# A change to a kernel

A Trainium2 kernel in Tile. Each change is traced through the code before it is run; then its result is given, and at the end why.

## The inputs

From the reference program:

~~~python
D_MODEL = 1024
BATCH = 1
SEQ = 512
DEPTH = 2
GRID_W = 64
CTX_LEN = 256
EPS = 1e-6
CONV_DIM = 512
CONV_WIDTH = 31
MLSTM_HEADS = 4
MLSTM_QK = 64
MLSTM_V = 128
MLSTM_CHUNK = 64
AB_SIZES = (CONV_DIM, CONV_DIM, MLSTM_HEADS * MLSTM_QK, MLSTM_HEADS * MLSTM_QK,
            MLSTM_HEADS * MLSTM_V, MLSTM_HEADS * MLSTM_V, 4 * MLSTM_HEADS)
AB_IN = sum(AB_SIZES)
AB_OUT = CONV_DIM + MLSTM_HEADS * MLSTM_V
MLA_HEADS = 16
MLA_Q_LORA = 512
MLA_KV_LORA = 256
MLA_NOPE = 64
MLA_ROPE = 32
MLA_V = 64
MLA_QK = MLA_NOPE + MLA_ROPE
MLA_IN = MLA_Q_LORA + MLA_KV_LORA + MLA_ROPE
ROPE_BASE = 10000.0
ATTN_BLOCK = 128
FFN_DIM = 2816
FFN_CONV_WIDTH = 3
DA_HEADS = 4
DA_HEAD_DIM = 64
DA_V_DIM = 2 * DA_HEAD_DIM
DA_QK = 2 * DA_HEADS * DA_HEAD_DIM
DA_WIDTH = DA_HEADS * DA_V_DIM
DIL_GROUPS = ((128, 1), (512, 4), (2048, 16))
DB_HEADS = 8
DB_HEAD_DIM = 64
DB_WIDTH = DB_HEADS * DB_HEAD_DIM
N_BRANCH = 2
FFN_HIDDEN = -(-8 * D_MODEL // (3 * 256)) * 256
Q_BLOCK = 128
def setup_inputs(seed=0):
    out = dict(first_inputs(seed))
    for name, value in second_inputs(seed + 1).items():
        if name != "x":
            out[name + "_2"] = value
    return out
def setup_inputs(seed=0):
    import zlib
    import numpy as np
    out = dict(_drawn_inputs(seed))
    spreads = {}
    factors = {'ab_ln_b': 4.162,
     'mla_q_norm': 8.0,
     'mla_q_gain': 8.0,
     'mla_k_gain': 8.0,
     'ffn_conv_b': 4.343}
    for name, (base, spread) in spreads.items():
        noise = np.random.default_rng([zlib.crc32(name.encode()), seed]).standard_normal(out[name].shape)
        drawn = base * np.exp(spread * noise) if base else spread * noise
        out[name] = jnp.asarray(drawn.astype(out[name].dtype))
    for name, factor in factors.items():
        out[name] = (out[name] * factor).astype(out[name].dtype)
    return out
~~~

## The kernel

This version passes the check below. Parts that the changes do not touch are left out, as marked.

~~~python
import math
from contextlib import ExitStack
import numpy as np
import concourse.bass as bass
import concourse.tile as tile
import concourse.bacc as bacc
from concourse import mybir
from concourse.bass_utils import run_bass_kernel_spmd
F32 = mybir.dt.float32
F32R = mybir.dt.float32r
AF = mybir.ActivationFunctionType
ALU = mybir.AluOpType
AX = mybir.AxisListType
PSUM = bass.MemoryType.PSUM
P = 128
D = 1024
KD = 8
T = 512
TC = 256
TA = T + TC
EPS = 1e-6
BIG = -1e30
FF = 2816
NF = 22
PARTS = (4, 4, 4, 4, 3, 3)
WC = 1024
GELU_C = 0.7978845608028654
CONVW = 31
SEQ_B = (1, 0, 5, 4, 3, 2)
_PAR = {}
_off = 0
for _n, _w in (
    ("c", 8), ("c_ctx", 8), ("ada_b0", 48), ("ada_b1", 48), ("gate_bias", 1),
    ("conv_w", 4 * CONVW), ("conv_b", 4), ("ln_g", 4), ("ln_b", 4), ("head_gain", 4),
    ("q_norm", 4), ("kv_norm", 2), ("q_gain", 1), ("k_gain", 1), ("q_rope", 32), ("k_rope", 32),
    ("fcw0", 66), ("fcb0", 22), ("fcw1", 66), ("fcb1", 22),
    ("mix_pre0", 8), ("mix_post0", 8), ("ffn_pre0", 8), ("ffn_post0", 8), ("subln0", 1),
    ("mix_pre1", 8), ("mix_post1", 8), ("ffn_pre1", 8), ("ffn_post1", 8), ("subln1", 1),
):
    _PAR[_n] = (_off, _w)
    _off += _w
NPAR = _off
_CON = {}
_off = 0
for _n, _w in (
    ("I", 128), ("J", 128), ("NI", 128), ("NJ", 128), ("sel", 2), ("mF", 128), ("mB", 128),
    ("mcos", 64), ("msin", 64),
):
    _CON[_n] = (_off, _w)
    _off += _w
NCON = _off
def _consts():
    con = np.zeros((P, NCON), np.float32)
    def put(n, a):
        o, w = _CON[n]
        con[:, o : o + w] = a
    eye = np.eye(P, dtype=np.float32)
    put("I", eye)
    put("J", eye[::-1])
    put("NI", -eye)
    put("NJ", -eye[::-1])
    r = np.arange(P)
    sel = np.zeros((P, 2), np.float32)
    sel[r % 32 == 0, 0] = 1.0
    sel[r % 32 == 1, 1] = 1.0
    put("sel", sel)
    j, i = r[:, None], r[None, :]
    put("mF", np.where(i >= j, 0.0, BIG).astype(np.float32))
    put("mB", np.where(i <= j, 0.0, BIG).astype(np.float32))
    f32 = np.float32
    t = np.arange(T)
    inv = (f32(10000.0) ** (-np.arange(0, 16, 2, dtype=f32) / f32(16))).astype(f32)
    row, col = (t // 64).astype(f32), (t % 64).astype(f32)
    ang = np.concatenate([row[:, None] * inv, col[:, None] * inv], 1)
    put("mcos", np.cos(ang).astype(f32).reshape(4, P, 16).transpose(1, 0, 2).reshape(P, 64))
    put("msin", np.sin(ang).astype(f32).reshape(4, P, 16).transpose(1, 0, 2).reshape(P, 64))
    return con
def _rope2():
    f32 = np.float32
    inv = (f32(1.0) / (f32(10000.0) ** (np.arange(0, 64, 2, dtype=f32) / f32(64)))).astype(f32)
    ang = np.arange(T, dtype=f32)[:, None] * inv[None, :]
    c, s = np.cos(ang).astype(f32).T, np.sin(ang).astype(f32).T
    cc = np.concatenate([c, c, c, c], 0)
    ss = np.concatenate([-s, s, -s, s], 0)
    return np.ascontiguousarray(np.stack([cc, ss], 1))
V0 = (448, 64, 192, 320)
TX = T + 64
def _dilmask():
    m = np.full((P, 4, 512), BIG, np.float32)
    i = np.arange(P)
    tok = [(t + np.arange(P)) % T for t in V0]
    for b in range(4):
        tq = b + 4 * i
        for s in range(4):
            rows = i // 32 == s
            tk = np.concatenate([tok[s], tok[(s + 1) % 4]])
            m[rows, b, :256] = np.where(np.abs(tk[None, :] - tq[:, None]) <= 64, 0.0, BIG)[rows]
        dt = np.abs(i[:, None] - i[None, :])
        m[:, b, 256:384] = np.where(dt <= 64, 0.0, BIG)
        m[:, b, 384:512] = np.where(dt % 4 == 0, 0.0, BIG)
    return m
def _chunks(w, kt, mc):
    k, m = w.shape
    a = w.reshape(k // (P * kt), kt, P, m // mc, mc)
    a = a.transpose(3, 0, 2, 1, 4)
    return np.ascontiguousarray(a).reshape(-1, P, kt * mc)
def _cols(v, n):
    return np.ascontiguousarray(np.asarray(v).reshape(n, P).T)
def host(inputs):
    g = {k: np.asarray(v) for k, v in inputs.items()}
    a = {}
    a["xT"] = np.ascontiguousarray(
        np.concatenate([g["ctx"][0], g["x"][0]], 0).T.reshape(KD, P, TA)
    )
    par = np.zeros((P, NPAR), np.float32)
    def put(n, v):
        o, w = _PAR[n]
        v = np.asarray(v)
        par[: v.shape[0], o : o + w] = v.reshape(v.shape[0], w)
    put("c", _cols(g["c"], 8))
    put("c_ctx", _cols(g["c_ctx"], 8))
    for l in range(2):
        put(f"ada_b{l}", _cols(g["ada_b"][l], 48))
        put(f"fcw{l}", g["ffn_conv_w"][l].reshape(3, NF, P).transpose(2, 1, 0))
        put(f"fcb{l}", _cols(g["ffn_conv_b"][l], NF))
        put(f"mix_pre{l}", _cols(g["norm_mix_pre_2"][l], 8))
        put(f"mix_post{l}", _cols(g["norm_mix_post_2"][l], 8))
        put(f"ffn_pre{l}", _cols(g["norm_ffn_pre_2"][l], 8))
        put(f"ffn_post{l}", _cols(g["norm_ffn_post_2"][l], 8))
        put(f"subln{l}", _cols(g["subln_g_2"][l], 1))
    put("gate_bias", g["ab_gate_bias"][0].reshape(16, 1))
    put("conv_w", g["ab_conv_w"][0].reshape(CONVW, 4, P).transpose(2, 1, 0))
    put("conv_b", _cols(g["ab_conv_b"][0], 4))
    put("ln_g", _cols(g["ab_ln_g"][0], 4))
    put("ln_b", _cols(g["ab_ln_b"][0], 4))
    put("head_gain", _cols(g["ab_head_gain"][0], 4))
    put("q_norm", _cols(g["mla_q_norm"][0], 4))
    put("kv_norm", _cols(g["mla_kv_norm"][0], 2))
    rp = np.concatenate([np.arange(0, 32, 2), np.arange(1, 32, 2)])
    for n in ("q", "k"):
        v = g[f"mla_{n}_gain"][0]
        put(f"{n}_gain", np.concatenate([v[:64], np.ones(32, np.float32)]).reshape(96, 1))
        put(f"{n}_rope", np.broadcast_to(v[64:][rp].reshape(1, 32), (P, 32)))
# ... lines 144 to 180 left out
    for l in range(2):
# ... lines 182 to 184 left out
        vs = [w[:, 1024:1536]]
        qs = []
        for gi in range(3):
            b = 1536 * (gi + 1)
            qs.append(w[:, b : b + 512].reshape(D, 4, P))
            qs.append(w[:, b + 512 : b + 1024].reshape(D, 4, P))
            vs.append(w[:, b + 1024 : b + 1536])
        a[f"d_v{l}"] = _chunks(np.concatenate(vs, 1), 2, 512)
        a[f"l_qk{l}"] = _chunks(np.stack(qs, 2).reshape(D, 3072), 8, P)
        gt = w[:, 6144:].reshape(D, 2, 8, P).transpose(0, 2, 1, 3).reshape(D, 2048)
        a[f"d_gt{l}"] = _chunks(gt, 8, P)
# ... lines 196 to 198 left out
class Prog:
    def __init__(self, tc, I, dbg=None):
        self.tc, self.nc, self.I = tc, tc.nc, I
        self.dbg = dbg
        self.cnt = 0
    def par(self, n, lo=0, hi=None, rows=P):
        o, w = _PAR[n]
        return self.par_t[:rows, o + lo : o + (w if hi is None else hi)]
    def con(self, n):
        o, w = _CON[n]
        return self.con_t[:, o : o + w]
    def dump(self, name, aps):
        if self.dbg is None or name not in self.dbg:
            return
        for i, ap in enumerate(aps):
            c = 0
            for q in ap if isinstance(ap, list) else [ap]:
                self.nc.sync.dma_start(self.dbg[name][i][:, c : c + q.shape[1]], q)
                c += q.shape[1]
    def small(self, shape, name, dtype=F32):
        self.cnt += 1
        return self.sm.tile(shape, dtype, name=f"{name}_{self.cnt}", tag=name)
    def ps(self, tag="mm"):
        self.cnt += 1
        return self.psp.tile([P, 512], F32, name=f"ps_{tag}_{self.cnt}", tag=tag)
    def tl(self, pool, shape, tag, dtype=F32, bufs=None):
        self.cnt += 1
        return pool.tile(shape, dtype, name=f"{tag}_{self.cnt}", tag=tag, bufs=bufs)
    def raw(self, src, n=WC):
        t = self.tl(self.wp, [P, WC], "raw")
        self.nc.sync.dma_start(t[:, :n], src)
        return t
    def weights(self, src, n=WC):
        r = self.raw(src, n)
        h = self.tl(self.wp, [P, WC], "whi", F32R)
        l = self.tl(self.wp, [P, WC], "wlo", F32R)
        self.nc.scalar.copy(h[:, :n], r[:, :n])
        self.nc.vector.tensor_tensor(l[:, :n], r[:, :n], h[:, :n].bitcast(F32), ALU.subtract)
        return h, l
    def split(self, hi, lo, src, scale=None, bias=None):
        nc = self.nc
        if bias is not None:
            nc.scalar.activation(hi, src, AF.Identity, bias=bias)
            nc.vector.scalar_tensor_tensor(lo, src, bias, hi.bitcast(F32), ALU.add, ALU.subtract)
        elif scale is not None:
            nc.scalar.activation(hi, src, AF.Copy, scale=scale)
            nc.vector.scalar_tensor_tensor(lo, src, scale, hi.bitcast(F32), ALU.mult, ALU.subtract)
        else:
            nc.scalar.copy(hi, src)
            nc.vector.tensor_tensor(lo, src, hi.bitcast(F32), ALU.subtract)
    def mm3(self, out, a, b, first, last):
        mm = self.nc.tensor.matmul
        mm(out, a[0], b[0], start=first, stop=False)
        mm(out, a[0], b[1], start=False, stop=False)
        mm(out, a[1], b[0], start=False, stop=last)
    def fm(self, wts, rhs, segs, m=P, tag="mm"):
        mm = self.nc.tensor.matmul
        outs = [self.ps(tag) for _ in segs]
        n = len(wts)
        for k, (wh, wl, c) in enumerate(wts):
            xh, xl = rhs[k]
            for (w, x, f, s) in (
                (wh, xh, k == 0, False), (wh, xl, False, False), (wl, xh, False, k == n - 1)
            ):
                for o, (lo, hi) in zip(outs, segs):
                    mm(o[:m, : hi - lo], w[:, c : c + m], x[:, lo:hi], start=f, stop=s)
        return outs
    def tm(self, lhss, wts, n, tags=("mm",) * 5 + ("st",)):
        mm = self.nc.tensor.matmul
        outs = [self.ps(t) for _, t in zip(lhss, tags)]
        for k, (wh, wl, c) in enumerate(wts):
            ws = slice(c, c + n)
            for o, lhs in zip(outs, lhss):
                ah, al = lhs[k]
                mm(o[:, :n], ah, wh[:, ws], start=(k == 0), stop=False)
                mm(o[:, :n], ah, wl[:, ws], start=False, stop=False)
                mm(o[:, :n], al, wh[:, ws], start=False, stop=(k == len(wts) - 1))
        return outs
    def rstd(self, blocks, dim, eps, name, src=None):
        nc = self.nc
        n = len(blocks)
        st = self.ps("st")
        for i, b in enumerate(blocks):
            for p0, c in b if isinstance(b, list) else [(0, b)]:
                nc.tensor.matmul(
                    st[p0 : p0 + c.shape[1], i : i + 1], c, self.ones[: c.shape[0], 0:1], start=True, stop=True
                )
        return self.rstd_of(st[:, :n], n, dim, eps, name)
    def rstd_of(self, ss, n, dim, eps, name):
        nc = self.nc
        v = self.small([P, n], "rv_" + name)
        nc.vector.tensor_scalar(v, ss, 1.0 / dim, eps, ALU.mult, ALU.add)
        r = self.small([P, n], "rs_" + name)
        nc.gpsimd.tensor_tensor(r, v, self.nhalf[:, :n], ALU.pow)
        return r
    def over(self, cols, out, mat="I"):
        for i, c in enumerate(cols):
            self.nc.tensor.matmul(
                out[:, i * P : (i + 1) * P], c.to_broadcast([P, P]), self.con(mat), start=True, stop=True
            )
        return out
    def xs(self, k, a, b):
        return self.xl[k][:, a - TC : b - TC] if a >= TC else self.xc[k][:, a:b]
    def silu_c(self):
        nc = self.nc
        th = self.small([P, 16], "cth")
        cs = self.par_t[:, _PAR["c"][0] : _PAR["c"][0] + 16]
        nc.scalar.activation(th, cs, AF.Tanh, scale=0.5)
        s = self.small([P, 16], "csl")
        nc.vector.scalar_tensor_tensor(s, th, 1.0, cs, ALU.add, ALU.mult)
        nc.vector.memset(self.sc, 0.0)
        for i in range(2):
            nc.vector.tensor_scalar_mul(self.sc[:, :, i : i + 1], s[:, 8 * i : 8 * i + 8].unsqueeze(2), 0.5)
    def ada(self, layer, ch):
        nc = self.nc
        ps = self.ps("ad")
        for kg in range(4):
# ... lines 316 to 323 left out
            if kg < 3:
                yield
        row = self.tl(self.adp, [P, 512], "adarow")
        nc.scalar.copy(row, ps)
# ... lines 328 to 337 left out
        if ch in (2, 3, 8, 9):
            nc.vector.tensor_scalar_add(mod[:, 4 * ch : 4 * ch + 4, :], mod[:, 4 * ch : 4 * ch + 4, :], 1.0)
        yield
    def side(self, n=1):
        for _ in range(n):
            next(self.side_work, None)
    def m(self, layer, s, d, i):
        return self.mod[layer][:, 8 * s + d, i : i + 1]
# ... lines 346 to 357 left out
        Rl = self.ps("st")
# ... lines 359 to 362 left out
            Rc = self.ps("st")
# ... lines 364 to 372 left out
    SEG = [(TC, TA), (0, TC)]
    def fmk(self, src, rhs, segs, n=KD):
        wh, wl = self.weights(src, n * P)
        return self.fm([(wh, wl, P * k) for k in range(n)], rhs, segs)
    def mixer0(self, hs):
        nc, tc, I = self.nc, self.tc, self.I
        SEG = self.SEG
        with tc.tile_pool(name="m0hm", bufs=1) as hmp:
            hm = [hmp.tile([P, TA], F32, name=f"hm{h}") for h in range(4)]
            with tc.tile_pool(name="m0a", bufs=1) as mp, tc.tile_pool(name="m0t", bufs=2) as tp:
# ... lines 383 to 391 left out
                for i in range(4):
                    t = mp.tile([P, TA], F32, name=f"qk{i}")
                    for o, (a, b) in zip(self.fmk(I["ab_fm"][i], hs, SEG), SEG):
                        nc.scalar.activation(t[:, a:b], o[:, : b - a], AF.Copy, scale=1.0 if i < 2 else 0.125)
                    qk.append(t)
                    self.side(2)
                wv = [self.weights(I["ab_v"][i]) for i in range(4)]
                os = self.tm(
# ... lines 400 to 403 left out
                for tb, o in enumerate(os):
                    t = mp.tile([P, 4, 129], F32, name=f"v1_{tb}")
# ... lines 406 to 410 left out
            with tc.tile_pool(name="m0b", bufs=1) as mp, tc.tile_pool(name="m0c", bufs=2) as tp:
                cw = mp.tile([P, 4 * CONVW], F32, name="cw")
# ... lines 413 to 415 left out
                for j in range(4):
# ... lines 417 to 420 left out
                    hl = [mp.tile([P, TA], F32R, name=f"mx{j}{i}") for i in range(2)]
                    self.split(hl[0], hl[1], th, scale=0.5)
                    mix[1].append(hl)
                mix[0] = [[self.tl(self.hp, [P, TA], "h", F32R) for _ in range(2)] for _ in range(4)]
                self.conv_norm(tp, accs, mix[0])
                mix = mix[0] + mix[1]
                self.dump("mix", [t.bitcast(F32) for hl in mix for t in hl])
                for d in range(KD):
                    for o, (a, b), i in zip(self.fmk(I["ab_o"][d], mix, SEG), SEG, (0, 1)):
# ... lines 430 to 432 left out
    def conv31(self, mp, tp, j, hs, cw):
        nc = self.nc
        self.side(2)
        SEG = self.SEG
        L = TA + 15
# ... lines 438 to 448 left out
        acc = mp.tile([P, L], F32, name=f"conv{j}")
# ... lines 450 to 465 left out
    def conv_norm(self, tp, accs, mix):
        nc = self.nc
        L = TA + 15
# ... lines 469 to 473 left out
        st = self.ps("st")
# ... lines 475 to 478 left out
        def both(cols):
            l, c = self.ps("st"), self.ps("st")
            self.over([cols[:, 2 + i : 3 + i] for i in range(4)], l)
            self.over([cols[:, i : i + 1] for i in range(2)], c)
            return ((TC, TA, TC + 15, l), (0, TC, 0, c))
        R = both(mu)
# ... lines 485 to 494 left out
        R = both(rs)
# ... lines 496 to 507 left out
    def gates0(self, mp, tp, G16):
        nc = self.nc
        pt = self.ps("st")
        for tb in range(6):
            nc.tensor.transpose(pt[:, 16 * tb : 16 * tb + 16], G16[:, tb * P : tb * P + P], self.con("I")[:16, :16])
        gt = mp.tile([P, 6, 2, 2, 4], F32, name="gt")
        nc.scalar.copy(gt.rearrange("p t d x h -> p (t d x h)"), pt[:, :96])
        f = mp.tile([P, 6, 2, 4], F32, name="g_f")
        z = mp.tile([P, 48], F32, name="g_z")
        e = mp.tile([P, 48], F32, name="g_e")
        z2 = mp.tile([P, 48], F32, name="g_z2")
        p = mp.tile([P, 48], F32, name="g_p")
# ... lines 520 to 533 left out
        LI = self.tl(tp, [P, TA], "S768", bufs=4)[:36]
        LF = self.tl(tp, [P, TA], "S768", bufs=4)[:36]
# ... lines 536 to 538 left out
                o = self.ps("st")
                for i in range((b - a) // P):
                    sb = s0 + i
                    nc.tensor.matmul(o[0:4, i * P : i * P + P], src(sb, 0), self.con("I"), start=True, stop=True)
# ... lines 543 to 550 left out
        F_ = self.tl(tp, [P, TA], "GB")[:36]
# ... lines 552 to 555 left out
        T3 = mp.tile([P, 3, 6, 36], F32, name="g_T3")
        for xi, src in enumerate((LI, LF, F_)):
            o = self.ps("st")
            for sb in range(6):
                nc.tensor.transpose(o[:, 36 * sb : 36 * sb + 36], src[:, sb * P : sb * P + P], self.con("I")[:36, :36])
            nc.scalar.copy(T3[:, xi].rearrange("p t c -> p (t c)"), o[:, :216])
        o = self.ps("st")
        ov = o[:, :72].rearrange("p (x t h) -> p x t h", x=3, t=6)
        nc.tensor.matmul(ov, self.con("J"), T3[:, :, :, 32:36], start=True, stop=True)
        TB = mp.tile([P, 3, 6, 4], F32, name="g_TB")
        nc.scalar.copy(TB.rearrange("p x t h -> p (x t h)"), o[:, :72])
        FLO = mp.tile([P, 6, 2, 4], F32, name="g_FLO")
# ... lines 568 to 570 left out
        def gcol(d, h, tb):
            return T3[:, 0, tb, h : h + 1] if d == 0 else TB[:, 0, SEQ_B[tb], h : h + 1]
        def Gcol(d, h, tb):
            return T3[:, 1, tb, h : h + 1] if d == 0 else T3[:, 1, SEQ_B[tb], 32 + h : 33 + h]
        return gcol, Gcol, FLO
    def mlstm(self, tp, q, k_, v1, gate, hm):
        nc = self.nc
        gcol, Gcol, FLO = gate
        for h in range(4):
            self.side(4)
            r0 = 64 * (h % 2)
            qh, kh = q[h // 2][r0 : r0 + 64], k_[h // 2][r0 : r0 + 64]
            S = {}
            GB = []
            for d in range(2):
                l, c = self.ps("st"), self.ps("st")
# ... lines 587 to 649 left out
                            start=(n == 0), stop=(n == len(js) - 1),
                        )
                    pn.append(o)
                    nc.vector.tensor_copy(den[:, d : d + 1], o[:, 128:129])
                nc.vector.scalar_tensor_tensor(rd, den, -1.0, den, ALU.mult, ALU.max)
                nc.vector.tensor_tensor(rd, rd, FLO[:, ib, :, h], ALU.max)
                nc.vector.reciprocal(rd, rd)
                nc.vector.tensor_scalar_mul(hs[:, ib, :], pn[0][:, :128], rd[:, 0:1])
                nc.vector.scalar_tensor_tensor(hs[:, ib, :], pn[1][:, :128], rd[:, 1:2], hs[:, ib, :], ALU.mult, ALU.add)
                sq = self.tl(tp, [P, P], "hsq")
                nc.scalar.activation(sq, hs[:, ib, :], AF.Square, accum_out=ss[:, ib : ib + 1])
            rs = self.rstd_of(ss, 6, 128, EPS, "l6")
            nc.vector.tensor_tensor(hs, hs, rs.unsqueeze(2).to_broadcast([P, 6, P]), ALU.mult)
            for a, b in ((0, TC), (TC, TA)):
                pt = self.ps("st")
                for i in range((b - a) // P):
                    nc.tensor.transpose(pt[:, i * P : i * P + P], hs[:, a // P + i, :], self.con("I"))
                nc.vector.tensor_scalar_mul(hm[h][:, a:b], pt[:, : b - a], self.par("head_gain", h, h + 1))
    def conv_ffn(self, layer, hs, ctx):
        nc, tc, I = self.nc, self.tc, self.I
        segs = self.SEG if ctx else self.SEG[:1]
        lo = 0 if ctx else TC
        W = TA - lo
        with tc.tile_pool(name=f"f{layer}", bufs=1) as fp:
            j0 = 0
            pend = None
            dn = 0
            for pi, kt in enumerate(PARTS):
                hid = []
                for j in range(j0, j0 + kt):
                    hid.append(self.ffn_pair(fp, layer, j, hs, segs, lo, W))
                    self.side(2)
                j0 += kt
                if pend is not None:
                    self.ffn_down(layer, *pend, segs, lo)
                pend = (pi, hid, dn)
                dn += kt * P * D
            self.ffn_down(layer, *pend, segs, lo)
    def ffn_pair(self, fp, layer, j, hs, segs, lo, W):
        nc = self.nc
        og = self.fmk(self.I[f"fup{layer}"][2 * j], hs, segs)
        ov = self.fmk(self.I[f"fup{layer}"][2 * j + 1], hs, segs)
        w = [self.par(f"fcw{layer}", 3 * j + i, 3 * j + i + 1) for i in range(3)]
        y = self.tl(fp, [P, W], "fy")
        for (a, b), o in zip(segs, og):
            a, b, n = a - lo, b - lo, b - a
            nc.scalar.activation(
                y[:, a:b], o[:, :n], AF.Identity, scale=w[1], bias=self.par(f"fcb{layer}", j, j + 1)
            )
            nc.vector.scalar_tensor_tensor(y[:, a + 1 : b], o[:, : n - 1], w[0], y[:, a + 1 : b], ALU.mult, ALU.add)
            nc.vector.scalar_tensor_tensor(y[:, a : b - 1], o[:, 1:n], w[2], y[:, a : b - 1], ALU.mult, ALU.add)
        t = self.tl(fp, [P, W], "ft")
        nc.scalar.activation(t, y, AF.Square, scale=math.sqrt(0.044715))
        nc.vector.scalar_tensor_tensor(t, t, 1.0, y, ALU.add, ALU.mult)
        nc.scalar.activation(t, t, AF.Tanh, scale=GELU_C)
        nc.vector.scalar_tensor_tensor(t, t, 1.0, y, ALU.add, ALU.mult)
        for (a, b), o in zip(segs, ov):
            a, b, n = a - lo, b - lo, b - a
            nc.vector.scalar_tensor_tensor(t[:, a:b], t[:, a:b], 0.5, o[:, :n], ALU.mult, ALU.mult)
        hl = (self.tl(fp, [P, W], "hid", F32R, bufs=16), self.tl(fp, [P, W], "hid", F32R, bufs=16))
        self.split(hl[0], hl[1], t)
        return hl
    def ffn_down(self, layer, pi, hid, off, segs, lo):
        nc = self.nc
        kt = len(hid)
        n = kt * 256
        segs = [(a - lo, b - lo) for a, b in segs]
        for m2 in range(4):
            src = self.I[f"fdn{layer}"][off + m2 * P * n : off + (m2 + 1) * P * n].rearrange("(p c) -> p c", p=P)
            wh, wl = self.weights(src, n)
            self.side()
            for mi in range(2):
                d = 2 * m2 + mi
                os = self.fm([(wh, wl, 256 * k + P * mi) for k in range(kt)], hid, segs)
                for o, (a, b), i in zip(os, segs, (0, 1)):
                    xs = self.xs(d, lo + a, lo + b)
                    nc.vector.scalar_tensor_tensor(xs, o[:, : b - a], self.m(layer, 5, d, i), xs, ALU.mult, ALU.add)
    def mixer1a(self, mp, hs):
        nc, tc, I = self.nc, self.tc, self.I
        SEG = self.SEG
        if True:
            cq = [[mp.tile([P, T], F32R, name=f"cq{k}{i}") for i in range(2)] for k in range(4)]
            ckv = [[mp.tile([P, TA], F32R, name=f"ckv{k}{i}") for i in range(2)] for k in range(2)]
            KR = mp.tile([P, 6, 32], F32, name="KR")
            krs = mp.tile([P, 6], F32, name="krs")
            with tc.tile_pool(name="m1t", bufs=2) as tp, self.psums(5, 3):
                acc = self.tl(tp, [P, TA], "sqa")
                for k in range(2):
                    s = acc if k == 0 else self.tl(tp, [P, TA], "sqt")
                    for o, (a, b) in zip(self.fmk(I["m_ckv"][k], hs, SEG), SEG):
                        self.split(ckv[k][0][:, a:b], ckv[k][1][:, a:b], o[:, : b - a], scale=self.par("kv_norm", k, k + 1))
                        nc.scalar.activation(s[:, a:b], o[:, : b - a], AF.Square)
                nc.gpsimd.tensor_tensor(acc, acc, s, ALU.add)
                rc = self.rstd([acc[:, i * P : i * P + P] for i in range(6)], 256, EPS, "rc")
                wh, wl = self.weights(I["m_kr"][0], 256)
                kr = self.tl(tp, [32, TA], "kr")
                for o, (a, b) in zip(self.fm([(wh, wl, 32 * k) for k in range(KD)], hs, SEG, m=32), SEG):
                    nc.scalar.copy(kr[:, a:b], o[:32, : b - a])
                pt = self.ps("st")
                for tb in range(6):
                    nc.tensor.transpose(pt[:, 32 * tb : 32 * tb + 32], kr[:, tb * P : tb * P + P], self.con("I")[:32, :32])
                k0 = self.tl(tp, [P, 6, 32], "k0")
                nc.scalar.copy(k0.rearrange("p t c -> p (t c)"), pt[:, :192])
                ksq = self.tl(tp, [P, 6, 32], "ksq")
                nc.vector.tensor_tensor(ksq, k0, k0, ALU.mult)
                nc.vector.tensor_reduce(krs, ksq, AX.X, ALU.add)
                tabs = {}
                for n in ("q", "k"):
                    tb_ = mp.tile([P, 4, 4, 16], F32, name=f"rt_{n}")
                    g = self.par(f"{n}_rope")
                    for i, (cs, lo) in enumerate((("mcos", 0), ("msin", 16), ("msin", 0), ("mcos", 16))):
                        nc.vector.tensor_tensor(
                            tb_[:, i], self.con(cs).rearrange("p (t c) -> p t c", t=4),
                            g[:, lo : lo + 16].unsqueeze(1).to_broadcast([P, 4, 16]), ALU.mult,
                        )
                    tabs[n] = tb_
                nc.vector.tensor_tensor(KR[:, 0:2], k0[:, 0:2], self.par("k_rope").unsqueeze(1).to_broadcast([P, 2, 32]), ALU.mult)
                tk = tabs["k"]
                t1 = self.tl(tp, [P, 4, 16], "t1")
                for o, i, j, op in ((0, 0, 1, ALU.subtract), (16, 2, 3, ALU.add)):
                    nc.vector.tensor_tensor(KR[:, 2:6, o : o + 16], k0[:, 2:6, 0:16], tk[:, i], ALU.mult)
                    nc.vector.tensor_tensor(t1, k0[:, 2:6, 16:32], tk[:, j], ALU.mult)
                    nc.vector.tensor_tensor(KR[:, 2:6, o : o + 16], KR[:, 2:6, o : o + 16], t1, op)
                acc = self.tl(tp, [P, TA], "sqa")
                for k in range(4):
                    (o,) = self.fmk(I["m_cq"][k], hs, SEG[:1])
                    self.split(cq[k][0], cq[k][1], o, scale=self.par("q_norm", k, k + 1))
                    if k == 0:
                        nc.scalar.activation(acc[:, :T], o, AF.Square)
                    else:
                        s = self.tl(tp, [P, TA], "sqt")
                        nc.scalar.activation(s[:, :T], o, AF.Square)
                        nc.gpsimd.tensor_tensor(acc[:, :T], acc[:, :T], s[:, :T], ALU.add)
                rq = self.rstd([acc[:, i * P : i * P + P] for i in range(4)], 512, EPS, "rq")
            self.lat = (cq, ckv, KR, krs, rc, rq, tabs)
    def mixer1b(self):
        nc, tc, I = self.nc, self.tc, self.I
        cq, ckv, KR, krs, rc, rq, tabs = self.lat
        if True:
            with tc.tile_pool(name="m1b", bufs=2) as tp, self.psums(2, 2, 2):
                for qd in range(4):
                    K, V = self.mla_kv(tp, qd, ckv, rc, KR, krs)
                    Q, qs = self.mla_q(tp, qd, cq, rq, tabs["q"])
                    ohl = [self.mla_pair(tp, K, V, Q, qs, 2 * i) for i in range(2)]
                    for mg in range(2):
                        w = self.weights(I["m_o"][mg * 4 + qd])
                        for di in range(4):
                            d = 4 * mg + di
                            (o,) = self.fm([(w[0], w[1], 512 * k + P * di) for k in range(2)], ohl, [(0, T)])
                            xs = self.xs(d, TC, TA)
                            nc.vector.scalar_tensor_tensor(xs, o, self.m(1, 2, d, 0), xs, ALU.mult, ALU.add)
    def mla_kv(self, tp, qd, ckv, rc, KR, krs):
        nc = self.nc
        w = self.weights(self.I["m_ukv"][qd])
        Ks, Vs = [], []
        for tb in range(6):
            sl = slice(tb * P, tb * P + P)
            (o,) = self.tm([[(c[0][:, sl], c[1][:, sl]) for c in ckv]], [(w[0], w[1], 512 * k) for k in range(2)], 512)
            v = self.tl(tp, [P, 256], "V", bufs=12)
            nc.scalar.activation(v, o[:, 256:512], AF.Copy, scale=rc[:, tb : tb + 1])
            k = self.tl(tp, [P, 4, 96], "K", bufs=12)
            nc.vector.tensor_scalar_mul(
                k[:, :, 0:64], o[:, 0:256].rearrange("p (h c) -> p h c", h=4), rc[:, tb : tb + 1]
            )
            sq = self.tl(tp, [P, 4, 96], "qsq")
            nc.scalar.activation(sq[:, :, 0:64], k[:, :, 0:64], AF.Square)
            ss = self.small([P, 4], "kss")
            nc.vector.tensor_reduce(ss, sq[:, :, 0:64], AX.X, ALU.add)
            nc.vector.tensor_scalar(ss, ss, krs[:, tb : tb + 1], 1.0, ALU.add, ALU.mult)
            rk = self.rstd_of(ss, 4, 96, EPS, "k4")
            nc.vector.tensor_tensor(k[:, :, 0:64], k[:, :, 0:64], rk.unsqueeze(2).to_broadcast([P, 4, 64]), ALU.mult)
            nc.vector.tensor_tensor(
                k[:, :, 64:96], KR[:, tb].unsqueeze(1).to_broadcast([P, 4, 32]),
                rk.unsqueeze(2).to_broadcast([P, 4, 32]), ALU.mult,
            )
            Ks.append(k)
            Vs.append(v)
        return Ks, Vs
    def mla_q(self, tp, qd, cq, rq, tab):
        nc = self.nc
        ws = [self.weights(self.I["m_uq"][qd * 2 + i], 768) for i in range(2)]
        Qs, scs = [], []
        for tb in range(4):
            sl = slice(tb * P, tb * P + P)
            (o,) = self.tm(
                [[(c[0][:, sl], c[1][:, sl]) for c in cq]],
                [(ws[k // 2][0], ws[k // 2][1], 384 * (k % 2)) for k in range(4)], 384,
            )
            q = self.tl(tp, [P, 4, 96], "Q", bufs=8)
            nc.scalar.activation(q.rearrange("p h c -> p (h c)"), o[:, :384], AF.Copy, scale=rq[:, tb : tb + 1])
            sq = self.tl(tp, [P, 4, 96], "qsq")
            nc.scalar.activation(sq, q, AF.Square)
            ss = self.small([P, 4], "kss")
            nc.vector.tensor_reduce(ss, sq, AX.X, ALU.add)
            r = self.rstd_of(ss, 4, 96, EPS, "k4")
            sc = self.tl(self.sm, [P, 2, 4], "qsc", bufs=8)
            nc.vector.tensor_scalar_mul(sc[:, 0], r, 96.0 ** -0.5)
            nc.vector.tensor_scalar_mul(sc[:, 1], r, -(96.0 ** -0.5))
            t = self.tl(tp, [P, 4, 4, 16], "rot")
            r1, r2 = q[:, :, 64:80], q[:, :, 80:96]
            for i, src in enumerate((r1, r2, r1, r2)):
                nc.gpsimd.tensor_tensor(t[:, i], src, tab[:, i, tb].unsqueeze(1).to_broadcast([P, 4, 16]), ALU.mult)
            nc.vector.tensor_tensor(r1, t[:, 0], t[:, 1], ALU.subtract)
            nc.vector.tensor_tensor(r2, t[:, 2], t[:, 3], ALU.add)
            Qs.append(q)
            scs.append(sc)
        return Qs, scs
    def mla_pair(self, tp, K, V, Q, qs, h0):
        nc = self.nc
        ident = self.con("I")
        kT, qT = [], []
        for h in (h0, h0 + 1):
            kt = self.tl(tp, [96, TA], "kT", bufs=4)
            for a, n in ((0, 4), (4, 2)):
                pt = self.ps("st")
                for i in range(n):
                    nc.tensor.transpose(pt[:96, i * P : i * P + P], K[a + i][:, h, :], ident)
                dst, src = kt[:, a * P : (a + n) * P], pt[:96, : n * P]
                if a == 0:
                    nc.scalar.activation(dst, src, AF.Copy, scale=self.par("k_gain", rows=96))
                else:
                    nc.vector.tensor_scalar_mul(dst, src, self.par("k_gain", rows=96))
            qt = self.tl(tp, [96, T], "qT", bufs=4)
            pt = self.ps("st")
            for i in range(4):
                nc.tensor.transpose(pt[:96, i * P : i * P + P], Q[i][:, h, :], ident)
            nc.scalar.activation(qt, pt[:96], AF.Copy, scale=self.par("q_gain", rows=96))
            kT.append(kt)
            qT.append(qt)
        hl = [self.tl(tp, [P, T], "mo", F32R, bufs=6) for _ in range(2)]
        for g in range(2):
            pTs = []
            for i, h in enumerate((h0, h0 + 1)):
                pT = self.tl(tp, [P, 6, 256], "pT", bufs=3)
                pTs.append(pT)
                for qi in range(2):
                    qb = 2 * g + qi
                    s = self.psp.two()
                    for c in range(2):
                        nc.tensor.matmul(
                            s[:, c, :384], qT[i][:, qb * P : qb * P + P], kT[i][:, c * 384 : c * 384 + 384],
                            start=True, stop=True,
                        )
                    mx = self.small([P, 1], "mx")
                    nc.vector.tensor_reduce(mx, s[:, :, :384], AX.XY, ALU.max)
                    nb = self.small([P, 1], "nb")
                    nc.vector.tensor_tensor(nb, mx, qs[qb][:, 1, h : h + 1], ALU.mult)
                    p = self.tl(tp, [P, TA], "p", bufs=4)
                    sm = self.small([P, 1], "sm")
                    nc.scalar.activation(
                        p.rearrange("p (c n) -> p c n", c=2), s[:, :, :384], AF.Exp, bias=nb,
                        scale=qs[qb][:, 0, h : h + 1], accum_out=sm,
                    )
                    rs = self.small([P, 1], "rsm")
                    nc.vector.reciprocal(rs, sm)
                    nc.vector.tensor_scalar_mul(p, p, rs)
                    for a, n in ((0, 4), (4, 2)):
                        pt = self.ps("st")
                        for j in range(n):
                            nc.tensor.transpose(pt[:, j * P : j * P + P], p[:, (a + j) * P : (a + j + 1) * P], ident)
                        dst = pT[:, a : a + n, qi * P : qi * P + P]
                        src = pt[:, : n * P].rearrange("p (k q) -> p k q", k=n)
                        if (a == 0) == (qi == 0):
                            nc.vector.tensor_copy(dst, src)
                        else:
                            nc.scalar.copy(dst, src)
            o = self.ps()[:, :256]
            for kb in range(6):
                for i, h in enumerate((h0, h0 + 1)):
                    nc.tensor.matmul(
                        o[64 * i : 64 * i + 64], V[kb][:, 64 * h : 64 * h + 64],
                        pTs[i][:, kb, :], start=(kb == 0), stop=(kb == 5),
                    )
            qs_ = slice(g * 256, g * 256 + 256)
            self.split(hl[0][:, qs_], hl[1][:, qs_], o)
        return hl
    def prenorm(self, tp, x, g, xg, atag="nacc", stag="nsq", wrap=False):
        nc = self.nc
        acc = self.tl(tp, [P, T], atag, bufs=self.NB[atag])
        for k in range(KD):
            self.split(xg[k][0][:, :T], xg[k][1][:, :T], x[k], scale=self.par(g, k, k + 1))
            if wrap:
                for t in xg[k]:
                    nc.gpsimd.tensor_copy(t[:, T:TX], t[:, :64])
            if k == 0:
                nc.scalar.activation(acc, x[k], AF.Square)
            else:
                s = self.tl(tp, [P, T], stag, bufs=self.NB[stag])
                nc.scalar.activation(s, x[k], AF.Square)
                nc.gpsimd.tensor_tensor(acc, acc, s, ALU.add)
        return acc
    NB = {"nacc": 1, "nsq": 2, "rsw": 3, "p": 4}
    def postnorm(self, x, y, acc, g):
        nc = self.nc
        r = self.rstd([acc[:, i * P : i * P + P] for i in range(4)], D, EPS, "x4")
        R = self.ps("st")
        self.over([r[:, i : i + 1] for i in range(4)], R)
        for k in range(KD):
            nc.vector.scalar_tensor_tensor(y[k], y[k], self.par(g, k, k + 1), R, ALU.mult, ALU.mult)
            nc.vector.tensor_tensor(x[k], x[k], y[k], ALU.add)
    def rope(self, ap, ps):
        nc = self.nc
        out = self.tl(ap, [P, T], "qk", bufs=self.QK)
        nc.scalar.copy(out, ps)
        sw = self.tl(ap, [P, T], "rsw", bufs=3)
        for a in (0, 64):
            nc.scalar.dma_start(sw[a : a + 32], out[a + 32 : a + 64])
            nc.scalar.dma_start(sw[a + 32 : a + 64], out[a : a + 32])
        nc.vector.tensor_tensor(out, out, self.CR, ALU.mult)
        nc.gpsimd.tensor_tensor(sw, sw, self.SR, ALU.mult)
        nc.vector.tensor_tensor(out, out, sw, ALU.add)
        return out
    QK = 11
    def mixer2(self, l, x):
        nc, tc, I = self.nc, self.tc, self.I
        with tc.tile_pool(name=f"ma{l}", bufs=2) as ap:
            xg = [[self.tl(self.xgp, [P, TX], "xg", F32R) for _ in range(2)] for _ in range(KD)]
            tab = ap.tile([P, 2, T], F32, name="rope2", bufs=1)
            nc.sync.dma_start(tab, I["rope2"])
            acc = self.prenorm(ap, x, f"mix_pre{l}", xg, "rsw", "p", True)
            av = acc.rearrange("p (i b) -> p i b", b=4)
            r = self.rstd(
                [acc[:, i * P : i * P + P] for i in range(4)] + [av[:, :, b] for b in range(4)]
                + [[(0, acc[:, 448:]), (64, acc[:, :64])]] + [acc[:, t : t + P] for t in V0[1:]], D, EPS, "x12",
            )
            Rp = self.ps("st")
            self.over([r[:, i : i + 1] for i in range(4)], Rp)
            R = ap.tile([P, T], F32, name="R", bufs=1)
            nc.scalar.copy(R, Rp)
            nc.vector.tensor_tensor(tab, tab, R.unsqueeze(1).to_broadcast([P, 2, T]), ALU.mult)
            self.CR, self.SR = tab[:, 0], tab[:, 1]
            dm = ap.tile([P, 4, T], F32, name="dmask", bufs=1)
            nc.sync.dma_start(dm, I["dmask"])
            lam = self.lam(ap, l)
            of = [self.tl(ap, [P, T], "of", bufs=8) for _ in range(8)]
            nat = [lambda a, b=b: a[:, b * P : b * P + P] for b in range(4)]
            cls = [lambda a, b=b: a[:, b:T:4] for b in range(4)]
            win = [lambda a, t=t: a[:, t : t + P] for t in V0]
            va = self.values(ap, l, 0, xg, nat, r, 0)
            for h in range(4):
                self.diff_head(ap, l, h, xg, va, lam, of[h])
            vs = [self.values(ap, l, 1, xg, win, r, 8)]
            vs += [self.values(ap, l, i, xg, cls, r, 4) for i in (2, 3)]
            for hp in range(4):
                self.dil_pair(ap, l, hp, xg, vs, dm, of[4 + hp])
            mg = self.merge(ap, l, xg, R, of)
            ys = []
            acc = self.tl(ap, [P, T], "rsw", bufs=3)
            for d in range(KD):
                (o,) = self.fmk(I[f"d_wo{l}"][d], mg, [(0, T)])
                y = self.tl(ap, [P, T], "v", bufs=12)
                nc.scalar.copy(y, o)
                ys.append(y)
                if d == 0:
                    nc.scalar.activation(acc, o, AF.Square)
                else:
                    s = self.tl(ap, [P, T], "p", bufs=4)
                    nc.scalar.activation(s, o, AF.Square)
                    nc.gpsimd.tensor_tensor(acc, acc, s, ALU.add)
            self.postnorm(x, ys, acc, f"mix_post{l}")
    def merge(self, ap, l, xg, R, of):
        nc, I = self.nc, self.I
        o2 = []
        for k in range(8):
            tags = ("v", 12) if k < 6 else ("qk", self.QK)
            hl = [self.tl(ap, [P, T], tags[0], F32R, bufs=tags[1]) for _ in range(2)]
            self.split(hl[0], hl[1], of[k])
            o2.append(hl)
        lows = [self.tl(ap, [P, 4, T], "pT", F32R) for _ in range(2)]
        def gates(d):
            out = []
            for i in range(2):
                (gq,) = self.fmk(I[f"d_gt{l}"][2 * d + i], xg, [(0, T)])
                gt = self.tl(ap, [P, T], "qk", bufs=self.QK)
                nc.vector.tensor_tensor(gt, gq, R, ALU.mult)
                nc.scalar.activation(gt, gt, AF.Tanh, scale=0.5)
                out.append(gt)
            return out
        mg = []
        todo = [gates(d) for d in range(3)]
        for d in range(KD):
# ... lines 1031 to 1035 left out
            nc.gpsimd.tensor_tensor(gts[0], gts[0], gts[1], ALU.add)
            hl = [self.tl(ap, [P, T], "of", F32R, bufs=8), lows[d // 4][:, d % 4]]
            self.split(hl[0], hl[1], gts[0], scale=0.5)
            mg.append(hl)
            if d + 3 < KD:
                todo.append(gates(d + 3))
# ... lines 1042 to 1058 left out
        mm = nc.tensor.matmul
# ... lines 1060 to 1079 left out
    def diff_head(self, ap, l, h, xg, va, lam, of):
# ... lines 1081 to 1092 left out
                s = self.ps("st")
# ... lines 1094 to 1107 left out
            pt = self.ps("st")
# ... lines 1109 to 1119 left out
        R = self.ps("st")
# ... lines 1121 to 1137 left out
                s = self.ps("st")
# ... lines 1139 to 1159 left out
                pt = self.ps("st")
# ... lines 1161 to 1167 left out
        mm = nc.tensor.matmul
# ... lines 1169 to 1184 left out
    def ffn2(self, l, x):
        nc, tc, I = self.nc, self.tc, self.I
        with tc.tile_pool(name=f"sf{l}", bufs=1) as fp, tc.tile_pool(name=f"st{l}", bufs=2) as tp:
# ... lines 1188 to 1190 left out
            Rp = self.ps("st")
            self.over([r[:, i : i + 1] for i in range(4)], Rp)
            R = fp.tile([P, T], F32, name="fR")
            nc.scalar.copy(R, Rp)
            ys = [fp.tile([P, T], F32, name=f"fy{k}") for k in range(KD)]
            acc = self.tl(tp, [P, T], "nacc", bufs=1)
            def pair(j):
# ... lines 1198 to 1205 left out
                nc.vector.scalar_tensor_tensor(gs, gs, 0.5, th, ALU.mult, ALU.mult)
                hl = [self.tl(tp, [P, T], "hid", F32R, bufs=16) for _ in range(2)]
                self.split(hl[0], hl[1], gs)
                return hl
            def down(pi, hid, off):
                kt = len(hid)
# ... lines 1212 to 1240 left out
    def psums(self, mm, st, two=0, **more):
        return Psums(self, dict(mm=mm, st=st, two=two, **more))
    def run(self, out, stop=None):
        nc, tc, I = self.nc, self.tc, self.I
        self.NPOOL = 10
        self.stop = stop
        with (
            tc.tile_pool(name="cons", bufs=1) as cp,
            tc.tile_pool(name="small", bufs=4) as self.sm,
            tc.tile_pool(name="w", bufs=3) as self.wp,
        ):
            self.par_t = cp.tile([P, NPAR], F32, name="par")
            self.con_t = cp.tile([P, NCON], F32, name="con")
            nc.sync.dma_start(self.par_t, I["par"])
            nc.sync.dma_start(self.con_t, I["con"])
            self.ones = cp.tile([P, 1], F32, name="ones")
            nc.vector.memset(self.ones, 1.0)
            self.nhalf = cp.tile([P, 64], F32, name="nhalf")
            nc.vector.memset(self.nhalf, -0.5)
            self.sc = cp.tile([P, 8, 32], F32, name="sc")
            self.mod = [cp.tile([P, 48, 2], F32, name=f"mod{l}") for l in range(2)]
            self.silu_c()
            self.side_work = (s for l in range(2) for ch in range(12) for s in self.ada(l, ch))
            with tc.tile_pool(name="xl", bufs=1) as xp, ExitStack() as late:
                self.xl = [xp.tile([P, T], F32, name=f"xl{k}") for k in range(KD)]
# ... lines 1266 to 1269 left out
                self.xgp = late.enter_context(tc.tile_pool(name="xg", bufs=16))
# ... lines 1271 to 1279 left out
    def block1(self):
        nc, tc, I = self.nc, self.tc, self.I
        def both():
            return [[c, t] for c, t in zip(self.xc, self.xl)]
        def norm(layer, s, ctx=True):
            h = [[self.tl(self.hp, [P, TA], "h", F32R) for _ in range(2)] for _ in range(KD)]
            with tc.tile_pool(name=f"n{layer}{s}", bufs=2) as tp:
                self.modulated(tp, layer, s, h, ctx)
            return h
        with (
            tc.tile_pool(name="xc", bufs=1) as xp, tc.tile_pool(name="ad", bufs=1) as self.adp,
            tc.tile_pool(name="h1", bufs=16) as self.hp,
        ):
            self.xc = [xp.tile([P, TC], F32, name=f"xc{k}") for k in range(KD)]
# ... lines 1294 to 1296 left out
            with self.psums(5, 2, ad=1):
                self.side(16)
                h = norm(0, 0)
                self.dump("h0", [t.bitcast(F32) for hl in h for t in hl])
                self.mixer0(h)
                self.dump("x0", both())
# ... lines 1303 to 1310 left out
            self.mixer1a(m1.enter_context(tc.tile_pool(name="m1", bufs=1, side="right")), h)
# ... lines 1312 to 1316 left out
        with tc.tile_pool(name="h2", bufs=16) as self.hp, self.psums(5, 2, ad=1):
            self.conv_ffn(1, norm(1, 3, False), False)
        return True
class Psums:
    def __init__(self, prog, n):
        self.prog, self.n, self.cnt = prog, n, 0
        self.pools = {}
    def __enter__(self):
        self.cms = []
        for k, n in self.n.items():
            if n:
                self.prog.cnt += 1
                cm = self.prog.tc.tile_pool(name=f"ps{k}{self.prog.cnt}", bufs=n, space=PSUM)
                self.pools[k] = cm.__enter__()
                self.cms.append(cm)
        self.before = getattr(self.prog, "psp", None)
        self.prog.psp = self
        return self
    def __exit__(self, *e):
        for cm in reversed(self.cms):
            cm.__exit__(*e)
        self.prog.psp = self.before
    def tile(self, shape, dt, name, tag):
        return self.pools[tag].tile(shape, dt, name=name, tag=tag)
    def two(self):
        self.prog.cnt += 1
        return self.pools["two"].tile([P, 2, 512], F32, name=f"two_{self.prog.cnt}", tag="two")
def kernel(**inputs):
    arrays = host(inputs)
    nc = bacc.Bacc("TRN2", target_bir_lowering=False, num_devices=1)
    ins = {k: nc.dram_tensor("in_" + k, list(v.shape), F32, kind="ExternalInput").ap() for k, v in arrays.items()}
    out = nc.dram_tensor("out_0_dram", [KD, P, T], F32, kind="ExternalOutput").ap()
    with tile.TileContext(nc) as tc:
        Prog(tc, ins).run(out)
    r = run_bass_kernel_spmd(nc, [{"in_" + k: v for k, v in arrays.items()}], core_ids=[0])
    y = np.asarray(r.results[0]["out_0_dram"]).reshape(D, T)
    return np.ascontiguousarray(y.T).reshape(1, T, D)
~~~

## The check

Each version is built for the chip and then run in the instruction-level simulator with its race detector on. The run must end, and the outputs must be finite and agree with the reference within bounds. A version can fail by a data race, a semaphore race, a deadlock, NaN or inf, wrong values, a read of memory that it has not written, or a refusal by the build. The simulator fills memory that was never written with NaN and refuses most reads of bytes that still belong to an earlier tile. Tile gives a tile its slot at its first write; tiles of one tag take their slots in the order in which the code first writes them, while other ready work may be reordered; a deadlock over slots is found when the kernel is built.

## Change 1, to the kernel above

~~~diff
--- before.py
+++ after.py
@@ -1,5 +1,6 @@
 import math
 from contextlib import ExitStack
+from itertools import chain
 import numpy as np
 import concourse.bass as bass
 import concourse.tile as tile
@@ -787,10 +788,12 @@
         cq, ckv, KR, krs, rc, rq, tabs = self.lat
         if True:
             with tc.tile_pool(name="m1b", bufs=2) as tp, self.psums(2, 2, 2):
-                for qd in range(4):
-                    K, V = self.mla_kv(tp, qd, ckv, rc, KR, krs)
-                    Q, qs = self.mla_q(tp, qd, cq, rq, tabs["q"])
-                    ohl = [self.mla_pair(tp, K, V, Q, qs, 2 * i) for i in range(2)]
+                new = {}
+                def make(qd):
+                    new[qd] = ([], [], [], [])
+                    yield from self.mla_q(tp, qd, cq, rq, tabs["q"], *new[qd][2:])
+                    yield from self.mla_kv(tp, qd, ckv, rc, KR, krs, *new[qd][:2])
+                def out(qd, ohl):
                     for mg in range(2):
                         w = self.weights(I["m_o"][mg * 4 + qd])
                         for di in range(4):
@@ -798,10 +801,21 @@
                             (o,) = self.fm([(w[0], w[1], 512 * k + P * di) for k in range(2)], ohl, [(0, T)])
                             xs = self.xs(d, TC, TA)
                             nc.vector.scalar_tensor_tensor(xs, o, self.m(1, 2, d, 0), xs, ALU.mult, ALU.add)
-    def mla_kv(self, tp, qd, ckv, rc, KR, krs):
+                            yield
+                for _ in make(0):
+                    pass
+                left = iter(())
+                for qd in range(4):
+                    K, V, Q, qs = new.pop(qd)
+                    self.side_work = chain(make(qd + 1) if qd < 3 else (), left)
+                    ohl = [self.mla_pair(tp, K, V, Q, qs, 2 * i) for i in range(2)]
+                    self.side(99)
+                    left = out(qd, ohl)
+                for _ in left:
+                    pass
+    def mla_kv(self, tp, qd, ckv, rc, KR, krs, Ks, Vs):
         nc = self.nc
         w = self.weights(self.I["m_ukv"][qd])
-        Ks, Vs = [], []
         for tb in range(6):
             sl = slice(tb * P, tb * P + P)
             (o,) = self.tm([[(c[0][:, sl], c[1][:, sl]) for c in ckv]], [(w[0], w[1], 512 * k) for k in range(2)], 512)
@@ -824,11 +838,10 @@
             )
             Ks.append(k)
             Vs.append(v)
-        return Ks, Vs
-    def mla_q(self, tp, qd, cq, rq, tab):
+            yield
+    def mla_q(self, tp, qd, cq, rq, tab, Qs, scs):
         nc = self.nc
         ws = [self.weights(self.I["m_uq"][qd * 2 + i], 768) for i in range(2)]
-        Qs, scs = [], []
         for tb in range(4):
             sl = slice(tb * P, tb * P + P)
             (o,) = self.tm(
@@ -853,7 +866,7 @@
             nc.vector.tensor_tensor(r2, t[:, 2], t[:, 3], ALU.add)
             Qs.append(q)
             scs.append(sc)
-        return Qs, scs
+            yield
     def mla_pair(self, tp, K, V, Q, qs, h0):
         nc = self.nc
         ident = self.con("I")
@@ -885,6 +898,7 @@
                 for qi in range(2):
                     qb = 2 * g + qi
                     s = self.psp.two()
+                    self.side()
                     for c in range(2):
                         nc.tensor.matmul(
                             s[:, c, :384], qT[i][:, qb * P : qb * P + P], kT[i][:, c * 384 : c * 384 + 384],
~~~

### Trace

1. The diff, hunk by hunk.
   - Import: adds `chain`.
   - `mixer1b`: production of Q/K/V becomes generator `make(qd)`; the output projection becomes generator `out(qd, ohl)`. `self.side_work` is replaced by `chain(make(qd + 1) ..., left)`. Touches tags `Q`, `K`, `V`, `qsc`, `mo`, PSUM tags `mm`, `st`, `two`, and the weight tags `raw`, `whi`, `wlo`.
   - `mla_kv`, `mla_q`: results are appended to lists passed in, with one `yield` per `tb`.
   - `mla_pair`: one `self.side()` after `s = self.psp.two()`, before the score matmuls.

2. Is unfinished `ada` work lost when `self.side_work` is overwritten? `ada` yields three times for `kg < 3` and once at the end: 4 steps × 12 `ch` × 2 layers = 96. Visible calls before `mixer1b`: 16 in `block1`, 8 in the qk loop, 8 in `conv31`, 16 in `mlstm`, and in layer 0's `conv_ffn`, whose call is among the left-out lines, 22×2 + 6×4 = 68. The sum is 116, above 96. Parts of `ada` and `block1` are left out, but the printed counts exhaust the generator, so nothing is lost. Later `self.side(...)` calls meet an exhausted chain and `next(..., None)` returns None.

3. Are the lists complete before they are read? For qd=0, `for _ in make(0)` runs everything. For qd=1, `new.pop(1)` follows qd=0's `self.side(99)`, which drains `make(1)`. Each entry is complete: 6 K, 6 V, 4 Q, 4 `qsc`. The tuple `([], [], [], [])` passes `[2:]` to `mla_q` and `[:2]` to `mla_kv`, which matches `K, V, Q, qs`. This closes.

4. Do two generations of Q/K/V fit? `K` and `V` have `bufs=12` and 6 tiles per qd, so two generations give 12. `Q` and `qsc` have 8 and 4 per qd, so 8. `make(2)` runs inside qd=1's pairs, when generation 0's readers have all been emitted, so its slots come free. These tags hold exactly what is needed.

5. Trips of the side work, qd=1. `mla_pair` has g × i × qi = 2×2×2 = 8 calls of `self.side()`, so 16 per qd. `make(2)` has 4 + 6 = 10 yields, so sides 1–10 go to it. Side 11 finishes `make` and passes through `chain` to the first step of `left`, which is `out(0, ohl0)` with 2×4 = 8 yields.
   - pair 0: sides 1–8, all `make`.
   - pair 1, g=0: sides 9, 10 are `make`; sides 11, 12 are out steps 1, 2.
   - then pair 1's g=0 `o = self.ps()` and its `self.split`.
   - pair 1, g=1: sides 13–16 are out steps 3–6; then g=1's `o` and its `self.split`.
   - `self.side(99)`: out steps 7, 8.

6. How many `mo` tiles are alive then? `hl = [self.tl(tp, [P, T], "mo", F32R, bufs=6) for _ in range(2)]`. qd=0 writes four: m1, m2 (pair 0) and m3, m4 (pair 1). Every out(0) step runs `self.fm([... for k in range(2)], ohl, [(0, T)])`, which reads hi and lo of both `ohl` entries, so all of m1–m4 are read through out step 8. qd=1 pair 0 writes m5, m6, read by `out(1)` later still. Six slots are now full. Pair 1 of qd=1 writes m7 first in its g=0 `self.split(hl[0][:, qs_], hl[1][:, qs_], o)`, through `nc.scalar.copy(hi, src)`. That write needs a slot, and the earliest any slot frees is after out(0) step 8.

7. Does that alone block for ever? Steps 3–8 come later in code order than m7's write, but they do not depend on m7, and other ready work may be reordered ahead of it. Suspicion: what else do those steps need that the blocked write holds? Each needs one PSUM tile from `self.ps(tag)` with tag `mm`. `self.psums(2, 2, 2)` gives `mm` two slots, called A and B.

8. `mm` tiles in order of first write, from pair 1 g=0 on: o(g=0), out 3, out 4, out 5, out 6, o(g=1), out 7, out 8.
   - o(g=0) takes A. Its readers are the two instructions of `split`, which write m7 and m8. They wait for `mo` slots, so A stays held.
   - out 3 takes B, is read by the `scalar_tensor_tensor` into `xs`, and frees B. Steps 4, 5 and 6 likewise pass through B. Step 5 loads new weights through `raw`, `whi`, `wlo` (3 slots each), which m7 does not hold.
   - o(g=1) takes B. Its matmuls read `pTs` and V only; `pT` has `bufs=3`, and its fourth tile needs o(g=0)'s matmuls, which can run. Its readers are g=1's `split`, writing columns 256:512 of the same m7 and m8. Those tiles still have no slot, so B stays held.
   - out 7 needs a third `mm` slot. A and B are both held.

9. Can out 7 overtake o(g=1)? Tiles of one tag are first written in code order, and o(g=1) is written before `self.side(99)` emits out 7. So out 7 comes after o(g=1) on `mm`. Can g=1's `split` run without g=0's? It writes m7 too and needs the same slot. Can the slot come from m5, m6? Those await `out(1)`, which comes later. From m3, m4? Out 7 and 8 read them as `rhs[1]`.

10. The cycle is therefore: m7's first write waits for the release of one of m1–m4; that release waits for out(0) steps 7 and 8; out 7 waits for an `mm` slot; both `mm` slots wait for the splits that write m7. Every link is fixed by counts and tag order, so no reordering permitted by the tags breaks it.

11. Check against qd=0: `left` is `iter(())`, m1–m4 fit in six slots, and nothing blocks. For qd=3 `make` is `()`, so out(2) would run in sides 1–8 of pair 0 and finish before pair 1's split; that trip would be fine. qd=1 comes first, and qd=2 has the same arrangement.

12. Remaining places, briefly. `s = self.psp.two()` before `self.side()` takes its slot only at the score matmul, and no side step uses `two`. The small tags `kss`, `rv_k4`, `rs_k4` are produced and consumed within one step. No new operand form appears: engines and memories of every instruction are as before, and GpSimd still reads only SBUF in `rot`. `out` is exhausted before `xl` is used further.

13. Weighing: values, sources of the reads and engines hold up. The one finding is the slot cycle over `mo` (6) and `mm` (2) in qd=1, pair 1, certain by the counts and met when the kernel is built. The forecast is a deadlock over slots.

Verdict before the run: it deadlocks (chance of passing: 5 in 100).

### Result

The version deadlocked.

~~~text
DeadlockException: Deadlock detected!
Tile mo_1888_10613 (needed by I-10788, InstTensorCopy from kernel.py::248) is waiting for a slot of tag 'mo' of pool 'm1b' (bufs=6); all of that tag's slots are held by mo_1490_9325, mo_1491_9326, mo_1641_9819, mo_1642_9820, mo_1737_10119, mo_1738_10120.
Tile whi_2076_11248 (needed by I-11250, InstTensorCopy from kernel.py::236) is waiting for a slot of tag 'whi' of pool 'w' (bufs=3); all of that tag's slots are held by whi_1966_10857, whi_2003_10995, whi_2006_11001.
Tile raw_2263_11863 (needed by I-11864, InstDMACopy from kernel.py::230) is waiting for a slot of tag 'raw' of pool 'w' (bufs=3); all of that tag's slots are held by raw_2075_11246, raw_2184_11578, raw_2226_11725.
Tile ps_mm_1986_10937 (needed by I-10938, InstMatmult from kernel.py::265) is waiting for a slot of tag 'mm' of pool 'psmm1394' (bufs=2); all of that tag's slots are held by ps_mm_1943_10775, ps_mm_1985_10922.
Tile pT_2107_11341 (needed by I-11382, InstTensorCopy from kernel.py::927) is waiting for a slot of tag 'pT' of pool 'm1b' (bufs=3); all of that tag's slots are held by pT_2000_10991, pT_2039_11116, pT_2073_11244.
Tile ps_st_2136_11422 (needed by I-11423, InstMatmult from kernel.py::923) is waiting for a slot of tag 'st' of pool 'psst1395' (bufs=2); all of that tag's slots are held by ps_st_2121_11377, ps_st_2122_11383.
If the tiles on a line above must be live at the same time, raise bufs= for their tag or give some of them another tag.
  line 1363, in kernel: with tile.TileContext(nc) as tc:
~~~

## Trying a fix

Steps 8 to 10 found this cycle: mo_1888 is m7, the six holders are m1 to m6, ps_mm_1943 and ps_mm_1985 are the two o tiles, and ps_mm_1986 is out step 7. A repair must end out(0) before pair 1's split; running left first does so.

~~~diff
--- before.py
+++ after.py
@@ -808,5 +808,5 @@
                 for qd in range(4):
                     K, V, Q, qs = new.pop(qd)
-                    self.side_work = chain(make(qd + 1) if qd < 3 else (), left)
+                    self.side_work = chain(left, make(qd + 1) if qd < 3 else ())
                     ohl = [self.mla_pair(tp, K, V, Q, qs, 2 * i) for i in range(2)]
                     self.side(99)
~~~

The eight steps of out now fall in pair 0's eight sides, before its second split. Four old mo tiles plus two new make six; pair 1 then finds four free. make(qd + 1) takes pair 1's eight sides and two steps of self.side(99), so K and V still peak at 12, Q and qsc at 8. No mm tile spans a side, and whi peaks at three. No space is added. What remains is a fault that the deadlock hid. Chance of passing: 93 in 100.

The patched version passed the check.

The run confirms the reordered chain as a cure; the patched version was not run on a chip. It gives up the placing of make(2) and make(3) beside pair 0; both now start in pair 1. "K and V still peak at 12" is false for K: in code order it peaks at ten, because pair 1's head transposes end its old reads. "whi peaks at three" is false too: in code order two are live. The sentence that gives make(qd + 1) pair 1's eight sides and two steps of `self.side(99)` holds for qd=1 and qd=2 only. In qd=0 `left` is empty, so make(1) still takes pair 0's eight sides and two of pair 1's. "A repair must end out(0) before pair 1's split" is too strict: eight slots for `mo` would also break this cycle, and so would out steps 7 and 8 placed before o(g=1) in code order. Whether the larger `mo` fits is not shown.

## Why change 1 failed

Slots are finite and the tiles of one tag are first written in code order, as the check states. A reader deferred by `left = out(qd, ohl)` therefore must not need a slot that is held behind the tile waiting for its input's slots. Before the change each projection followed its own two pairs in code, so four `mo` tiles were live at most and no deferred reader stood behind a blocked split.

On a chip. The build stops while the instructions are being ordered, so no program exists and nothing reaches a chip.

The trace in hindsight. Steps 6 to 10 decided it, and the message confirms their cycle. Step 4 is wrong in one remark: it says its tags "hold exactly what is needed", but for `K` twelve slots are more than is needed. The old `K` tiles are last read by the transposes at the head of pair 1, and in qd=0 four new ones are written before that, which makes ten in code order. Its conclusion that two generations fit stands, and the verdict does not rest on it. The recount of 96 `ada` steps against 116 side calls agrees, though step 2 rested partly on left-out lines of `ada`, `block1` and the layer 0 `conv_ffn` call. The result settles step 7's doubt whether reordering could save the splits. The values and the end of `side_work` that steps 2, 3 and 12 examined were not run in the failing version; the patched version, which keeps that code apart from the order of the chain, bears them out.

To carry over. When a consumer is deferred into a later loop trip, count the slots of the tag it reads across both trips, and check whether the blocked writer's inputs hold slots of any tag, here the PSUM tag `mm`, that the deferred consumer still needs.
